# A change to a kernel

A Trainium2 kernel in raw Bass. Each change is traced through the code before it is run; then its result is given, and at the end why.

## The inputs

From the reference program:

~~~python
D_MODEL = 1024
BATCH = 1
SEQ = 1024
DEPTH = 2
GRID_W = 64
CTX_LEN = 256
RET_HEADS = 8
RET_DK = 64
RET_DV = 64
QK_WIDTH = RET_HEADS * RET_DK
RET_WIDTH = RET_HEADS * RET_DV
CONV_CH = 512
CONV_WIDTH = 31
MIX_WIDTH = RET_WIDTH + CONV_CH
D_FF = 4 * D_MODEL
CHUNK = 128
ROPE_BASE = 10000.0
LN_EPS = 1e-5
DEEPNORM_ALPHA = (2 * DEPTH) ** 0.25
DEEPNORM_BETA = (8 * DEPTH) ** -0.25
Q_OFF = 0
K_OFF = Q_OFF + QK_WIDTH
V_OFF = K_OFF + QK_WIDTH
G_OFF = V_OFF + RET_WIDTH
A_OFF = G_OFF + RET_WIDTH
B_OFF = A_OFF + CONV_CH
IN_WIDTH = B_OFF + CONV_CH
kernel_name = 'hybrid_retention_conformer_dit'
_drawn_inputs = setup_inputs
def setup_inputs(seed: int = 0) -> dict:
    key = jax.random.key(seed)
    ks = jax.random.split(key, 22)
    f32 = jnp.float32
    def nrm(k, shape, s):
        return jax.random.normal(k, shape, f32) * s
    base_rate = jnp.log(-jnp.log1p(-(2.0 ** (-5.0 - jnp.arange(RET_HEADS, dtype=f32)))))
    v_scale = jnp.ones((IN_WIDTH,), f32).at[V_OFF:G_OFF].set(DEEPNORM_BETA)
    return {
        'x': nrm(ks[0], (BATCH, SEQ, D_MODEL), 1.0),
        'c': nrm(ks[1], (BATCH, D_MODEL), 1.0),
        'ctx': nrm(ks[2], (BATCH, CTX_LEN, D_MODEL), 1.0),
        'c_ctx': nrm(ks[3], (D_MODEL,), 1.0),
        'w_ada': nrm(ks[4], (DEPTH, D_MODEL, 6 * D_MODEL), 0.5 * D_MODEL ** -0.5),
        'b_ada': nrm(ks[5], (DEPTH, 6 * D_MODEL), 0.01),
        'w_in': nrm(ks[6], (DEPTH, D_MODEL, IN_WIDTH), D_MODEL ** -0.5) * v_scale,
        'ret_log_rate_fwd': base_rate + nrm(ks[7], (DEPTH, RET_HEADS), 0.1),
        'ret_log_rate_bwd': base_rate + nrm(ks[8], (DEPTH, RET_HEADS), 0.1),
        'ret_gn_w': 1.0 + nrm(ks[9], (DEPTH, RET_WIDTH), 0.02),
        'ret_gn_b': nrm(ks[10], (DEPTH, RET_WIDTH), 0.02),
        'conv_w': nrm(ks[11], (DEPTH, CONV_WIDTH, CONV_CH), CONV_WIDTH ** -0.5),
        'conv_b': nrm(ks[12], (DEPTH, CONV_CH), 0.02),
        'conv_ln_w': 1.0 + nrm(ks[13], (DEPTH, CONV_CH), 0.02),
        'conv_ln_b': nrm(ks[14], (DEPTH, CONV_CH), 0.02),
        'w_out': nrm(ks[15], (DEPTH, MIX_WIDTH, D_MODEL), DEEPNORM_BETA * MIX_WIDTH ** -0.5),
        'ln1_w': 1.0 + nrm(ks[16], (DEPTH, D_MODEL), 0.02),
        'ln1_b': nrm(ks[17], (DEPTH, D_MODEL), 0.02),
        'w_ff1': nrm(ks[18], (DEPTH, D_MODEL, D_FF), D_MODEL ** -0.5),
        'w_ff2': nrm(ks[19], (DEPTH, D_FF, D_MODEL), DEEPNORM_BETA * D_FF ** -0.5),
        'ln2_w': 1.0 + nrm(ks[20], (DEPTH, D_MODEL), 0.02),
        'ln2_b': nrm(ks[21], (DEPTH, D_MODEL), 0.02),
    }
def setup_inputs(seed=0):
    import zlib
    import numpy as np
    out = dict(_drawn_inputs(seed))
    spreads = {}
    factors = {'b_ada': 6.312,
     'ret_log_rate_fwd': 22.648,
     'ret_log_rate_bwd': 22.712,
     'ret_gn_w': 41.925,
     'ret_gn_b': 41.938,
     'conv_b': 8.0,
     'conv_ln_w': 34.129,
     'conv_ln_b': 34.402}
    for name, (base, spread) in spreads.items():
        noise = np.random.default_rng([zlib.crc32(name.encode()), seed]).standard_normal(out[name].shape)
        drawn = base * np.exp(spread * noise) if base else spread * noise
        out[name] = jnp.asarray(drawn.astype(out[name].dtype))
    for name, factor in factors.items():
        out[name] = (out[name] * factor).astype(out[name].dtype)
    return out
~~~

## The kernel

This version passes the check below. Parts that the changes do not touch are left out, as marked.

~~~python
from contextlib import ExitStack
import numpy as np
import concourse.bass as bass
from concourse import mybir
from concourse.alu_op_type import AluOpType as ALU
F32 = mybir.dt.float32
F32R = mybir.dt.float32r
ACT = mybir.ActivationFunctionType
AX = mybir.AxisListType
P = 128
D = 1024
KT = D // P
DEPTH = 2
CTX_TILES, LAT_TILES = 2, 8
NT = CTX_TILES + LAT_TILES
# ... lines 16 to 25 left out
ALPHA = float((2 * DEPTH) ** 0.25)
# ... lines 27 to 34 left out
def tiles_of(layer):
    return list(range(0 if layer < DEPTH - 1 else CTX_TILES, NT))
def chunks_of(layer):
    lat = [(CTX_TILES, 4), (CTX_TILES + 4, 4)]
    return ([(0, CTX_TILES)] if layer < DEPTH - 1 else []) + lat
# ... lines 40 to 49 left out
def mix_in_plan(layer):
# ... lines 51 to 61 left out
        return max(n for n, st in enumerate(steps) if st[:2] == (kind, group[1]))
# ... lines 63 to 70 left out
    while n < len(steps) or posts or len(valued) < PAIRS * len(tiles) or pieces or finished or stored:
# ... lines 72 to 82 left out
        now = ready[:1] if ready and ready[0] in scored else []
# ... lines 84 to 119 left out
        room = 3 * width
# ... lines 121 to 162 left out
def layer_counts(l):
    n = len(tiles_of(l))
    runs = len(chunks_of(l))
    conv_steps, q_tiles, ret_steps = 4 * runs, PAIRS * NT, PAIRS * n
# ... lines 167 to 182 stand in the diff
        rot_part=4 * q_tiles, rot_done=2 * q_tiles,
        z_done=2 * n, z_read=2 * n)
# ... lines 185 to 195 left out
def build(nc, x, c, ctx, c_ctx, w_ada, b_ada, w_in, rate_f, rate_b, gn_w, gn_b, conv_w, conv_b,
          cln_w, cln_b, w_out, ln1_w, ln1_b, w_ff1, w_ff2, ln2_w, ln2_b, const_cols, const_rope, out):
    es = ExitStack()
    with es:
# ... lines 200 to 202 left out
        def sem(name):
            return es.enter_context(nc.semaphore(name))
# ... lines 205 to 208 left out
        x_d = nc.dram_tensor("residual_rows", (LAT_TILES * P, D), F32, kind="Internal").ap()
# ... lines 210 to 215 left out
        w_lo = sb("w_lo", [P, 4, UNIT], F32R)
# ... lines 217 to 223 stand in the diff
            state = [at]
# ... lines 225 to 235 left out
        keep = carver(0, KEEP)
        ident = keep(P)
        expo = keep(4)
        neg_half = keep(16)
# ... lines 240 to 247 left out
        modc = keep(4, 2, KT)
        bn = keep(2, 12)
        mv = keep(2, 2)
        rs = keep(2, 1)
        shift = keep(2, 1)
# ... lines 253 to 258 stand in the diff
        m = carver(XA, WORK)
# ... lines 260 to 288 left out
        ln1_rows = work[:, YA + P + 3 * D:YA + P + 5 * D].rearrange("p (a b) -> p a b", b=D)
# ... lines 290 to 294 left out
        ln2_rows = ada_whole
# ... lines 296 to 299 left out
        banks = [es.enter_context(nc.psum_tensor(f"bank{i}", [P, 512], F32)) for i in range(8)]
# ... lines 301 to 307 left out
        raw_in = [sem(f"raw_in{i}") for i in range(2)]
        w_high, w_ready, w_used = sem("w_high"), sem("w_ready"), sem("w_used")
        const_in, half_set = sem("const_in"), sem("half_set")
        cond_in, cond_ready = sem("cond_in"), sem("cond_ready")
        x_in = [sem(f"x_in{i}") for i in range(3)]
        ada_first_in = [sem(f"ada_first_in{i}") for i in range(8)]
# ... lines 314 to 320 stand in the diff
        def counted_before(l):
            base = {name: 0 for name in S}
            for before in range(l):
                for part in layer_counts(before):
                    for name, count in part.items():
                        base[name] += count
            return base
        BEFORE = [counted_before(l) for l in range(DEPTH)]
# ... lines 329 to 416 left out
        def split_low(pool, l, u):
            un = l * LAYER_UNITS + u
            pool.wait_ge(w_high, un + 1)
            s = slot_of(l, u)
            nc.gpsimd.tensor_tensor(slot(s, 1), raw[:, un % 2, :], slot(s, 0).bitcast(F32), ALU.subtract).then_inc(w_ready, 1)
# ... lines 422 to 425 left out
        def project(pe, l, u0, t, out_ps, first_tile, last_tile, done, part=slice(0, 512)):
# ... lines 427 to 443 left out
        N_IN0 = len(in_chunks(0, 0))
# ... lines 445 to 452 left out
        def last_block(l):
            chunks, T = chunks_of(l), tiles_of(l)
            seq = [("hidden", 0), ("hidden", 1)]
# ... lines 456 to 460 left out
        def by_vector(ln, j):
            return j % 2 == 1
        def beside_ln1(l):
            T, k, turns = tiles_of(l), 0, []
            items = in_chunks(l, 1)
# ... lines 466 to 472 stand in the diff
            return turns
# ... lines 474 to 481 left out
        def cond_of(t):
# ... lines 483 to 491 stand in the diff
            lat = 2 * REACH + CTX_TILES * P
            runs = [(CTX_TILES * P, 512, lat), (CTX_TILES * P + 512, 512, lat + 512)]
            return ([(0, CTX_TILES * P, 0)] if l < DEPTH - 1 else []) + runs
        def has_query(l, t):
            return t in tiles_of(l)
        def queries_before(l, q):
            return sum(has_query(l, i % NT) for i in range(q))
        def row_of(l, p, t):
            T = tiles_of(l)
# ... lines 501 to 503 left out
        def _(sp):
# ... lines 505 to 518 left out
                    sp.dma_start(ada_bias_rows(s, q), b_ada[l, j * D + q * 2 * P:j * D + (q + 1) * 2 * P].partition_broadcast(2)).then_inc(bias_in, 16)
            def modulation(l, which, done):
# ... lines 521 to 529 stand in the diff
                for i, r in enumerate((cln_w, cln_b)):
                    sp.dma_start(cln[:, i, :], r[l].rearrange("(k p) -> p k", p=P)).then_inc(S["conv_in"], 16)
                for ct in range(4):
                    sp.dma_start(cw[:, ct, :], conv_w[l, :, ct * P:(ct + 1) * P].rearrange("w p -> p w")).then_inc(S["conv_in"], 16)
# ... lines 534 to 539 left out
            sp.dma_start(X[:, 0:CTX_TILES, :], ctx.rearrange("a (t p) d -> p (a t) d", p=P)).then_inc(x_in[0], 16)
            for i, (t0, nt) in enumerate(chunks_of(DEPTH - 1)):
                rows_at = slice((t0 - CTX_TILES) * P, (t0 - CTX_TILES + nt) * P)
                sp.dma_start(X[:, t0:t0 + nt, :], x[0, rows_at, :].rearrange("(t p) d -> p t d", p=P)).then_inc(x_in[i + 1], 16)
            for l in range(DEPTH):
                s0, T = BEFORE[l], tiles_of(l)
                n = len(T)
                if l == 0:
# ... lines 548 to 559 stand in the diff
                    sp.wait_ge(mod_turned, ADA_FIRST)
                    ada_bias_load(ADA_FIRST)
                def rows_of(j):
                    t = T[j]
                    sp.dma_start(X[:, t, 0:512], o_d[l, t * P:(t + 1) * P, :]).then_inc(S["o_in"][j % 2], 16)
# ... lines 565 to 571 left out
                for a in plan:
                    if a[0] == "evac" and steps[a[1]][0] == "Q":
                        _, p, t = steps[a[1]]
# ... lines 575 to 578 left out
                    if a[0] == "values":
                        _, p, t, late = a
# ... lines 581 to 594 left out
                    if a[0] == "taps":
                        _, ct, a0, a1 = a
# ... lines 597 to 611 left out
                def residual(j):
                    t = T[j]
                    sp.wait_ge(S["mixtr_done"], s0["mixtr_done"] + j + 1)
                    if j >= 2:
                        sp.wait_ge(S["z_read"], s0["z_read"] + j - 1)
# ... lines 617 to 620 left out
                    else:
                        src = x[0, (t - CTX_TILES) * P:(t - CTX_TILES + 1) * P, :]
                    sp.dma_start(X[:, t, :], src).then_inc(S["res_in"][j % 2], 16)
                for i, r in enumerate((gn_w, gn_b)):
                    sp.dma_start(rows[:, i, :], r[l].partition_broadcast(P)).then_inc(S["rows_in"], 16)
# ... lines 626 to 631 stand in the diff
                    sp.wait_ge(S["mix_a"], s0["mix_a"] + j - 1)
                    gates_of(j)
                    residual(j - 2)
                residual(n - 2)
                residual(n - 1)
                for cd in range(2):
# ... lines 638 to 646 stand in the diff
                            sp.dma_start(ada_whole[:, i, :], w_ada[l + 1, (k + i) * P:(k + i + 1) * P, bass.ds(s * D, D)]).then_inc(piece_in, 32)
                    def ada_section(s, last):
# ... lines 649 to 675 left out
        def _(pe):
# ... lines 677 to 686 left out
            def transpose_step(l, which, j):
                s0, base = BEFORE[l], N_IN0 * which
                t0, n, k = in_chunks(l, which)[j]
# ... lines 690 to 697 left out
            for l in range(DEPTH):
# ... lines 699 to 702 left out
                def project_step(i):
# ... lines 704 to 710 left out
                    t0, nt = chunks_of(l)[t]
# ... lines 712 to 733 left out
                for a in plan:
# ... lines 735 to 759 left out
                    elif a[0] == "scores":
                        _, p, t, late = a
# ... lines 762 to 769 left out
                    elif a[0] == "values":
                        _, p, t, late = a
# ... lines 772 to 831 left out
                def hidden(b, ci, first, halves=(0, 1)):
                    t0, nt = chunks[ci]
# ... lines 834 to 900 left out
        def _(act):
# ... lines 902 to 915 left out
            def modulate_step(l, which, j):
                s0, base = BEFORE[l], N_IN0 * which
                t0, n, k = in_chunks(l, which)[j]
# ... lines 919 to 921 left out
                nc.scalar.activation(stream, stream, ACT.Identity,
                                     bias=modc[:, 2 * which, cd, k:k + 1], scale=modc[:, 2 * which + 1, cd, k:k + 1]).then_inc(S["mod_in"], 1)
            for l in range(DEPTH):
# ... lines 925 to 929 left out
                act.wait_ge(S["one_added"], s0["one_added"] + 1)
                for j in range(N_IN0):
                    if l == 0 and j in (KT, KT + 4):
                        load(l, 2 + (j > KT))
                    if l and j in (4, 12):
# ... lines 935 to 941 stand in the diff
                R = len(conv_ranges(l))
                act.wait_ge(S["zero_set"], s0["zero_set"] + 1)
                if l == 0:
                    ada_piece_load(ADA_FIRST, 0)
                for a in plan:
                    if a[0] == "load":
                        load(l, a[1])
                    elif a[0] == "ada_load":
                        _, s, k = a
# ... lines 951 to 957 stand in the diff
                        nc.scalar.activation(q_dec[:, :, 0], decay[:, 0, :], ACT.Exp, scale=expo[:, 0:1])
                        nc.scalar.activation(q_dec[:, :, 1], decay[:, 1, :], ACT.Exp, scale=expo[:, 1:2])
                        nc.scalar.activation(k_dec_raw[:, :, 0], decay[:, 0, :], ACT.Exp, scale=expo[:, 2:3])
                        nc.scalar.activation(k_dec_raw[:, :, 1], decay[:, 1, :], ACT.Exp, scale=expo[:, 3:4])
# ... lines 962 to 965 left out
                        act.wait_ge(S["mask_arg"], s0["mask_arg"] + 1)
                        nc.scalar.activation(masks, masks, ACT.Exp).then_inc(S["mask_exp"], 1)
                    elif a[0] == "evac":
# ... lines 969 to 979 left out
                        else:
# ... lines 981 to 983 left out
                            own = slice(0 if has_query(l, t) else P, 2 * P)
# ... lines 985 to 1008 left out
                    elif a[0] == "scores":
                        _, p, t, late = a
# ... lines 1011 to 1018 left out
                    elif a[0] == "values":
                        _, p, t, late = a
# ... lines 1021 to 1028 left out
                for st in range(n + 2):
# ... lines 1030 to 1034 left out
                    if j >= 0:
# ... lines 1036 to 1038 left out
                        for k in range(4):
                            turned = banks[1][:, k * P:(k + 1) * P]
# ... lines 1041 to 1053 left out
                    if 0 <= j < n:
                        act.wait_ge(S["cn_shift"], s0["cn_shift"] + j + 1)
                        nc.scalar.activation(X[:, T[j], 512:D], banks[4 + j % 2][:, :], ACT.Identity,
                                             bias=shift[:, j % 2, :], scale=rs[:, j % 2, :]).then_inc(S["cnorm"], 1)
# ... lines 1058 to 1062 left out
                load(l, IN_UNITS + OUT_UNITS + 1)
                act.wait_ge(S["one_added"], s0["one_added"] + 2)
# ... lines 1065 to 1070 stand in the diff
                HB, YB = 2 * len(chunks), 2 * n
                u0 = l * LAYER_UNITS + IN_UNITS + OUT_UNITS
                def hidden(b, j, first=False):
                    nt = chunks[j // 2][1]
# ... lines 1075 to 1077 left out
                    nc.scalar.activation(relu[:, j % 2, 0:nt * P], banks[j % 2][:, 0:nt * P], ACT.Relu).then_inc(S["relu_done"], 1)
# ... lines 1079 to 1093 left out
                for ci, (t0, nt) in enumerate(chunks):
                    if ci == 0:
                        load(l, IN_UNITS + OUT_UNITS + 2)
                    if ci == len(chunks) - 1:
                        for i in range(KT * ci, KT * (ci + 1)):
                            modulate_step(l, 1, i)
# ... lines 1100 to 1108 stand in the diff
                        hidden(b, j)
                    next_weights(b, [*rest_of(b + 1), mlp_unit_parts(l, b + 2, 0)])
                more = l + 1 < DEPTH
# ... lines 1112 to 1114 left out
                seq = last_block(l)
                for p in range(len(seq) + 1):
                    if p < len(seq) and seq[p][0] == "hidden":
                        hidden(NBLK - 1, seq[p][1])
                    if p and seq[p - 1][0] == "share":
                        normalise(l, "ln2", seq[p - 1][1])
                    if more and p - seq.index(("hidden", HB - 1)) in (0, 2):
# ... lines 1122 to 1127 stand in the diff
            pool.wait_ge(half_set, 1)
# ... lines 1129 to 1139 stand in the diff
                for a in plan:
                    if a[0] == "load":
                        split_low(pool, l, a[1])
                    elif a[0] == "evac" and steps[a[1]][0] == "Q":
                        _, p, t = steps[a[1]]
                        if q == 0:
                            pool.wait_ge(S["rope_in"], s0["rope_in"] + 32)
                            pool.wait_ge(S["kdec_done"], s0["kdec_done"] + 1)
# ... lines 1148 to 1175 left out
                for st in range(n + 1):
                    j = st - 1
                    if j >= 0:
# ... lines 1179 to 1186 left out
                        pool.wait_ge(S["silu_g"], s0["silu_g"] + j + 1)
                        nc.gpsimd.tensor_tensor(o, o, g_in[:, j % 2, :], ALU.mult).then_inc(S["mix_a"], 1)
                    if st < n:
                        pool.wait_ge(S["cn_var"], s0["cn_var"] + st + 1)
                        if st >= 2:
                            pool.wait_ge(S["cnorm"], s0["cnorm"] + st - 1)
                        nc.gpsimd.tensor_tensor(rs[:, st % 2, :], mv[:, st % 2, 1:2], neg_half[:, 0:1], ALU.pow).then_inc(S["cn_pow"], 1)
                        pool.wait_ge(S["gn_var"], s0["gn_var"] + st + 1)
                        nc.gpsimd.tensor_tensor(gstat[:, st % 2, 2 * HEADS:], gstat[:, st % 2, HEADS:2 * HEADS], neg_half[:, 0:HEADS], ALU.pow).then_inc(S["gn_pow"], 1)
                    if st in (1, 2):
# ... lines 1197 to 1223 stand in the diff
                    nc.gpsimd.tensor_tensor(raw[:, un % 2, :], raw[:, un % 2, :], gate2[:, 0, :], ALU.mult).then_inc(w_gated, 1)
                if l:
                    pool.wait_ge(S["gate2_in"], s0["gate2_in"] + 32)
                for u in (2, 3):
# ... lines 1228 to 1233 stand in the diff
                        if l and sl >= 2:
                            gate_weights(b, un)
                        pool.wait_ge(w_high, b * 4 + (un + 1))
                        nc.gpsimd.tensor_tensor(slot(mlp_slot(l, sl), 1), raw[:, un % 2, :], slot(mlp_slot(l, sl), 0).bitcast(F32), ALU.subtract).then_inc(w_ready, 1)
# ... lines 1238 to 1244 stand in the diff
            def link(ins):
                chained[0] += 1
                ins.then_inc(dve_chain, 1)
                dve.wait_ge(dve_chain, chained[0])
# ... lines 1249 to 1257 left out
            def split_step(l, which, j):
                s0, base = BEFORE[l], N_IN0 * which
                t0, n, k = in_chunks(l, which)[j]
                cols = slice(t0 * P, (t0 + n) * P)
                m32 = tr_bank(which, j)[:, 0:n * P]
                dve.wait_ge(S["mod_in"], s0["mod_in"] + base + j + 1)
                nc.vector.tensor_copy(x_hi[:, k, cols], m32).then_inc(S["hi_in"], 1)
                dve.wait_ge(S["hi_in"], s0["hi_in"] + base + j + 1)
                nc.vector.tensor_tensor(x_lo[:, k, cols], m32, x_hi[:, k, cols].bitcast(F32), ALU.subtract).then_inc(S["split_in"], 1)
            def row_stats(par, t, done):
                for half in range(2):
                    nc.vector.bn_stats(bn[:, par, 6 * half:6 * half + 6], X[:, t, half * 512:(half + 1) * 512]).then_inc(dve_chain, 1)
                chained[0] += 2
                dve.wait_ge(dve_chain, chained[0])
                link(nc.vector.bn_aggr(mv[:, par, :], bn[:, par, :]))
                nc.vector.tensor_scalar(mv[:, par, 1:2], mv[:, par, 1:2], EPS, None, ALU.add).then_inc(done, 1)
# ... lines 1274 to 1279 stand in the diff
                    xt = X[:, tiles_of(l)[j], :]
                    nc.vector.tensor_tensor(xt, xt, ln_rows[:, 0, :], ALU.mult).then_inc(S[ln + "_x"], 1)
            for l in range(DEPTH):
                s0, T = BEFORE[l], tiles_of(l)
                n = len(T)
                for s in range(0 if l else ADA_FIRST):
                    dve.wait_ge(mod_turned, s + 1)
                    turned = banks[s][:, 0:2 * P].rearrange("p (b q r) -> p b q r", b=2, r=32)[:, :, :, 0:2].rearrange("p b q c -> p c q b")
                    columns = modc[:, s, :, :].rearrange("p c (q b) -> p c q b", b=2)
                    last = nc.vector.tensor_scalar(columns, turned, float(s), None, ALU.add)
                if l == 0:
                    last.then_inc(S["one_added"], 1)
# ... lines 1292 to 1298 stand in the diff
                link(nc.vector.memset(u_t[:, :, UT - REACH:UT], 0.0))
                steps, plan = PLANS[l]
                qn, bs, as_ = ([sum(st[0] == kind for st in steps[:i]) for i in range(len(steps) + 1)] for kind in "QBA")
# ... lines 1302 to 1305 left out
                for a in plan:
                    if a[0] == "evac" and steps[a[1]][0] == "A":
                        i = a[1]
                        _, ct, r = steps[i]
                        t0, nt = chunks_of(l)[r]
# ... lines 1311 to 1321 left out
                        nc.vector.tensor_scalar(k_dec, k_dec_raw, K_SCALE, None, ALU.mult).then_inc(S["kdec_done"], 1)
# ... lines 1323 to 1331 left out
                    elif a[0] == "scan":
                        p = a[1]
                        base = 2 * NT * p
# ... lines 1335 to 1344 left out
                    elif a[0] == "scores":
                        _, p, t, late = a
# ... lines 1347 to 1351 left out
                    elif a[0] == "values":
                        _, p, t, late = a
# ... lines 1354 to 1369 left out
                    elif a[0] == "taps":
                        _, ct, a0, a1 = a
# ... lines 1372 to 1402 left out
                    nc.vector.scalar_tensor_tensor(X[:, T[j], 0:512], X[:, T[j], 0:512], ALPHA, z, ALU.mult, ALU.add).then_inc(S["z_read"], 1)
                def centre(j):
                    par = j % 2
                    o, mean, _, _ = heads_of(j)
# ... lines 1407 to 1409 left out
                    nc.vector.tensor_tensor(o, o, mean.unsqueeze(2).to_broadcast([P, HEADS, DK]), ALU.subtract).then_inc(S["gn_cent"], 1)
# ... lines 1411 to 1413 left out
                    nc.vector.tensor_scalar(mv[:, par, 1:2], mv[:, par, 1:2], EPS, None, ALU.add).then_inc(S["cn_var"], 1)
# ... lines 1415 to 1421 left out
                def variance(j):
                    _, _, var, _ = heads_of(j)
                    dve.wait_ge(S["sq_done"], s0["sq_done"] + j + 1)
                    link(nc.vector.tensor_reduce(var, sq.rearrange("p (h e) -> p h e", h=HEADS), AX.X, ALU.add))
                    nc.vector.tensor_scalar(var, var, 1.0 / DK, EPS, ALU.mult, ALU.add).then_inc(S["gn_var"], 1)
                def scale_heads(j):
                    o, _, _, rstd = heads_of(j)
                    dve.wait_ge(S["cn_pow"], s0["cn_pow"] + j + 1)
                    nc.vector.scalar_tensor_tensor(shift[:, j % 2, :], mv[:, j % 2, 0:1], -1.0, rs[:, j % 2, :], ALU.mult, ALU.mult).then_inc(S["cn_shift"], 1)
                    dve.wait_ge(S["gn_pow"], s0["gn_pow"] + j + 1)
                    nc.vector.tensor_tensor(o, o, rstd.unsqueeze(2).to_broadcast([P, HEADS, DK]), ALU.mult).then_inc(S["gn_norm"], 1)
# ... lines 1433 to 1435 left out
                for st in range(1, n + 4):
# ... lines 1437 to 1443 left out
                        low_part(st - 2)
# ... lines 1445 to 1452 stand in the diff
                        z = banks[2 + st % 2][:, :]
                        link(nc.vector.tensor_tensor(z, z, g_in[:, cond_of(T[st]), :], ALU.mult))
                        nc.vector.scalar_tensor_tensor(X[:, T[st], 512:D], X[:, T[st], 512:D], ALPHA, z, ALU.mult, ALU.add).then_inc(S["z_read"], 1)
                        dve.wait_ge(S["z_read"], s0["z_read"] + n + st + 1)
# ... lines 1457 to 1464 stand in the diff
                HB, YB = 2 * len(chunks), 2 * n
                def hidden(b, j, first):
                    t0, nt = chunks[j // 2]
                    cols = slice(t0 * P, (t0 + nt) * P)
                    w = nt * P
                    a32 = relu[:, j % 2, 0:w]
                    dve.wait_ge(S["relu_done"], s0["relu_done"] + b * HB + (j + 1))
                    nc.vector.tensor_tensor(a32, a32, a32, ALU.mult).then_inc(S["h_sq"], 1)
# ... lines 1473 to 1478 left out
                def share(b, first, tiles=range(n)):
                    for ti in tiles:
                        t = T[ti]
# ... lines 1482 to 1488 stand in the diff
                            dve.wait_ge(S["y_done"], s0["y_done"] + b * YB + (yi + 1))
                            gated = share_bank(l, yi)[:, :]
                            if not l:
                                nc.vector.tensor_tensor(gated, gated, gate2[:, cond_of(t), hc], ALU.mult).then_inc(S["y_gated"], 1)
                                dve.wait_ge(S["y_gated"], s0["y_gated"] + b * YB + (yi + 1))
                            nc.vector.tensor_tensor(X[:, t, hc], X[:, t, hc], gated, ALU.add).then_inc(S["y_read"], 1)
# ... lines 1495 to 1501 left out
                if l == 0:
                    with dve.Fori(0, 6) as s:
# ... lines 1504 to 1510 left out
                        for q in range(4):
                            row = ada_bias_rows(ADA_FIRST, q)
                            last = nc.vector.tensor_tensor(row, ps_ada[32 * q:32 * q + 2, 0:2 * P], row, ALU.add)
                        last.then_inc(ada_row, 1)
                with dve.Fori(1 if l else 13, NBLK - 1) as b:
                    for j in range(HB):
                        hidden(b, j, False)
# ... lines 1518 to 1525 stand in the diff
                    if p < len(seq) and seq[p][0] == "hidden":
                        hidden(NBLK - 1, seq[p][1], False)
                    elif p < len(seq):
                        ti = seq[p][1]
                        share(NBLK - 1, False, [ti])
                        dve.wait_ge(S["y_read"], s0["y_read"] + (NBLK - 1) * YB + 2 * (ti + 1))
                        row_stats(ti % 2, T[ti], S["ln2_var"])
# ... lines 1533 to 1539 stand in the diff
def kernel(**inputs):
    import concourse.bacc as bacc
# ... lines 1542 to 1550 left out
~~~

## The check

Each version is built for the chip and then run in the instruction-level simulator with its race detector on. The run must end, and the outputs must be finite and agree with the reference within bounds. A version can fail by a data race, a semaphore race, a deadlock, NaN or inf, wrong values, a read of memory that it has not written, or a refusal by the build. The simulator fills memory that was never written with NaN and refuses most reads of bytes that still belong to an earlier tile.

## Change 1, to the kernel above

~~~diff
--- before.py
+++ after.py
@@ -167,16 +167,15 @@
     t_in, t_mlp = (1 + runs if l else runs) * KT, runs * KT
     hidden, shares = 2 * runs * NBLK, 2 * n * NBLK
     each = {
-        1: "kdec_done mask_arg mask_exp zero_set",
         2: "dec_op one_added",
-        n: "scaled cvt_done cnorm cn_var cn_pow conv_aff gn_cent gn_var gn_pow gn_norm mix_a mixtr_done "
-           "cn_shift mix_hi mix_lo silu_g sq_done ln_var ln_pow ln_shift ln_act ln1_done ln2_var ln2_pow ln2_shift "
-           "ln2_act ln2_done",
-        n // 2: "ln_x ln_own ln2_x ln2_own",
+        n: "cvt_done cnorm cn_var cn_pow conv_aff gn_cent gn_var gn_pow gn_norm mix_a mixtr_done "
+           "cn_shift mix_hi mix_lo silu_g sq_done ln_var ln_pow ln_shift ln_act ln1_own ln1_done ln2_var ln2_pow ln2_shift "
+           "ln2_act",
+        1: "kdec_done mask_arg mask_exp zero_set rows_scaled",
     }
     counts = {name: k for k, names in each.items() for name in names.split()}
     counts.update(
-        small_in=96 if l else 32, mod2_in=64, conv_in=112, rope_in=32, rows_in=64, gate_in=64, gate2_in=32, ln2_in=32, cv_st=64,
+        small_in=128 if l else 32, mod2_in=96, ln2_done=LAT_TILES, ln2_own=LAT_TILES // 2 if l else LAT_TILES, ln2_x=LAT_TILES // 2 if l else 0, conv_in=112, rope_in=32, rows_in=64, gate_in=64, gate2_in=32, ln2_in=32, cv_st=64,
         tr_in=t_in + t_mlp, hi_in=t_in + t_mlp, mod_in=t_in + t_mlp, split_in=t_in + t_mlp, gn_aff=2 * n,
         proj_done=2 * conv_steps + q_tiles, post_evac=ret_steps,
         sig_done=conv_steps, glu_done=conv_steps, conv_op=4 * TAPS * runs, scan_op=2 * NT * PAIRS,
@@ -217,7 +216,7 @@
         h_hi = sb("h_hi", [P, 2, NTOK], F32R)
         h_lo = sb("h_lo", [P, 2, NTOK], F32R)
         raw = sb("raw", [P, 2, UNIT])
-        KEEP, Y_SIZE = 664, 6400
+        KEEP, Y_SIZE = 664 + 4 * KT, 6400
         WORK = KEEP + NT * D + Y_SIZE
         work = sb("work", [P, WORK])
         def carver(at, limit):
@@ -253,6 +252,8 @@
         cond = keep(KT, 2)
         cond_s = keep(KT, 2)
         gstat = keep(2, 3 * HEADS)
+        ln_cols = keep(2, KT)
+        ln_moved = keep(2, KT)
         XA = KEEP
         YA = XA + NT * D
         X = work[:, XA:YA].rearrange("p (t d) -> p t d", d=D)
@@ -314,7 +315,7 @@
         piece_in, bias_in = sem("piece_in"), sem("bias_in")
         ada_used, ada_row, ada_st, mod_turned = sem("ada_used"), sem("ada_row"), sem("ada_st"), sem("mod_turned")
         dve_chain, out_st, w_gated = sem("dve_chain"), sem("out_st"), sem("w_gated")
-        x_st = sem("x_st")
+        x_st = [sem(f"x_st{i}") for i in range(2)]
         counts, pairs = layer_counts(0)
         S = {name: sem(name) for name in counts}
         S.update({name: [sem(f"{name}{i}") for i in range(2)] for name in pairs})
@@ -466,7 +467,7 @@
             for turn in range(len(T) + 2):
                 turns.append([])
                 room = 8 if turn <= len(T) else KT * CTX_TILES * 2
-                while k < len(items) - KT and T.index(items[k][0] + items[k][1] - 1) + 4 <= turn and sum(items[i][1] for i in turns[-1]) < room:
+                while k < len(items) - KT and T.index(items[k][0] + items[k][1] - 1) + 2 <= turn and sum(items[i][1] for i in turns[-1]) < room:
                     turns[-1].append(k)
                     k += 1
             assert k == len(items) - KT
@@ -483,9 +484,9 @@
             return 1 if t < CTX_TILES else 0
         def ln_source_ready(eng, l, which, t_last):
             if which:
-                eng.wait_ge(S["ln1_done"], BEFORE[l]["ln1_done"] + tiles_of(l).index(t_last) + 1)
+                eng.wait_ge(S["ln_act"], BEFORE[l]["ln_act"] + tiles_of(l).index(t_last) + 1)
             elif l:
-                eng.wait_ge(S["ln2_done"], BEFORE[l - 1]["ln2_done"] + tiles_of(l - 1).index(t_last) + 1)
+                eng.wait_ge(S["ln2_act"], BEFORE[l - 1]["ln2_act"] + tiles_of(l - 1).index(t_last) + 1)
             else:
                 eng.wait_ge(x_in[[CTX_TILES - 1, CTX_TILES + 3, NT - 1].index(t_last)], 16)
         def conv_ranges(l):
@@ -521,9 +522,14 @@
                 for i, sec in enumerate((0, 1, 3, 4)[2 * which:2 * which + 2]):
                     for cd in range(2):
                         sp.dma_start(modc[:, 2 * which + i, cd, :], ada_d[l, cd, sec * D:(sec + 1) * D].rearrange("(k p) -> p k", p=P)).then_inc(done, 16)
+            def norm_columns(w, b, done):
+                for i, r in enumerate((w, b)):
+                    sp.dma_start(ln_cols[:, i, :], r.rearrange("(k p) -> p k", p=P)).then_inc(done, 16)
             def small_loads(l):
                 if l:
                     modulation(l, 0, S["small_in"])
+                    sp.wait_ge(S["one_added"], BEFORE[l - 1]["one_added"] + 2)
+                    norm_columns(ln2_w[l - 1], ln2_b[l - 1], S["small_in"])
                 for d, rate in enumerate((rate_f, rate_b)):
                     sp.dma_start(decay[:, d, :], rate[l].partition_broadcast(P)).then_inc(S["small_in"], 16)
                 sp.dma_start(cb, conv_b[l].rearrange("(k p) -> p k", p=P)).then_inc(S["conv_in"], 16)
@@ -548,12 +554,13 @@
                     small_loads(l)
                 else:
                     for i, (t0, nt) in enumerate(chunks_of(DEPTH - 1)):
-                        ln_source_ready(sp, l, 0, t0 + nt - 1)
+                        sp.wait_ge(S["ln2_done"], BEFORE[l - 1]["ln2_done"] + t0 + nt - CTX_TILES)
                         rows_at = slice((t0 - CTX_TILES) * P, (t0 - CTX_TILES + nt) * P)
-                        sp.dma_start(x_d[rows_at, :].rearrange("(t p) d -> p t d", p=P), X[:, t0:t0 + nt, :]).then_inc(x_st, 16)
+                        sp.dma_start(x_d[rows_at, :].rearrange("(t p) d -> p t d", p=P), X[:, t0:t0 + nt, :]).then_inc(x_st[i], 16)
                 sp.wait_ge(S["split_in"], s0["split_in"] + N_IN0)
                 if l:
-                    sp.wait_ge(x_st, 32)
+                    for i in range(2):
+                        sp.wait_ge(x_st[i], 16)
                 sp.dma_start(dist, const_cols[:, P:3 * P].rearrange("p (a b) -> p a b", b=P)).then_inc(S["rope_in"], 16)
                 sp.dma_start(rope, const_rope).then_inc(S["rope_in"], 16)
                 if l == 0:
@@ -626,6 +633,9 @@
                 for cd in range(2):
                     sp.dma_start(gate_row[:, cd, :], ada_d[l, cd, 2 * D:2 * D + 512].partition_broadcast(P)).then_inc(S["rows_in"], 16)
                 modulation(l, 1, S["mod2_in"])
+                if l:
+                    sp.wait_ge(S["one_added"], s0["one_added"] + 1)
+                norm_columns(ln1_w[l], ln1_b[l], S["mod2_in"])
                 for j in range(2, n):
                     sp.wait_ge(S["cvt_done"], s0["cvt_done"] + j - 1)
                     rows_of(j)
@@ -638,9 +648,10 @@
                     sp.dma_start(g_in[:, cd, :], ada_d[l, cd, 2 * D + 512:3 * D].partition_broadcast(P)).then_inc(S["gate_in"], 16)
                 for i, r in enumerate((ln1_w, ln1_b)):
                     sp.dma_start(ln1_rows[:, i, :], r[l].partition_broadcast(P)).then_inc(S["gate_in"], 16)
-                sp.wait_ge(S["ln1_done"], s0["ln1_done"] + n)
+                sp.wait_ge(S["z_read"], s0["z_read"] + 2 * n)
                 for cd in range(2):
                     sp.dma_start(gate2[:, cd, :], ada_d[l, cd, 5 * D:6 * D].partition_broadcast(P)).then_inc(S["gate2_in"], 16)
+                sp.wait_ge(S["ln1_done"], s0["ln1_done"] + n)
                 if l + 1 < DEPTH:
                     def ada_pair(s, k):
                         for i in range(2):
@@ -935,7 +946,8 @@
                         load(l, 2 + (j > 4))
                     modulate_step(l, 0, j)
                 if l:
-                    act.wait_ge(x_st, 32)
+                    for i in range(2):
+                        act.wait_ge(x_st[i], 16)
                 act.wait_ge(S["split_in"], s0["split_in"] + N_IN0)
                 steps, plan = PLANS[l]
                 qn, bs, as_ = ([sum(st[0] == kind for st in steps[:i]) for i in range(len(steps) + 1)] for kind in "QBA")
@@ -951,7 +963,7 @@
                         act.wait_ge(ada_used, KT * s + k)
                         ada_piece_load(s, k)
                     elif a[0] == "masks":
-                        act.wait_ge(S["small_in"], s0["small_in"] + (96 if l else 32))
+                        act.wait_ge(S["small_in"], s0["small_in"] + (128 if l else 32))
                         nc.scalar.activation(decay, decay, ACT.Exp).then_inc(S["dec_op"], 1)
                         act.wait_ge(S["dec_op"], s0["dec_op"] + 1)
                         act.wait_ge(const_in, 32)
@@ -1065,6 +1077,9 @@
                 for turn, steps_now in enumerate(beside_ln1(l)):
                     if 1 <= turn <= n:
                         normalise(l, "ln", turn - 1)
+                    if turn == 2:
+                        act.wait_ge(S["gate_in"], s0["gate_in"] + 64)
+                        nc.scalar.activation(ln1_rows, ln1_rows, ACT.Copy, scale=ALPHA).then_inc(S["rows_scaled"], 1)
                     for i in steps_now:
                         modulate_step(l, 1, i)
                 chunks = chunks_of(l)
@@ -1100,9 +1115,6 @@
                         load(l, IN_UNITS + OUT_UNITS + 3)
                     hidden(0, 2 * ci, True)
                     hidden(0, 2 * ci + 1, True)
-                    act.wait_ge(S["tr_in"], s0["tr_in"] + N_IN0 + KT * (ci + 1))
-                    for t in range(t0, t0 + nt):
-                        nc.scalar.activation(X[:, t, :], X[:, t, :], ACT.Copy, scale=ALPHA).then_inc(S["scaled"], 1)
                 next_weights(0, [*rest_of(1), mlp_unit_parts(l, 2, 0)])
                 with act.Fori(1, NBLK - 2) as b:
                     for j in range(HB):
@@ -1122,6 +1134,10 @@
                         load(l + 1, (p - seq.index(("hidden", HB - 1))) // 2)
         @block.gpsimd
         def _(pool):
+            def norm_rows(t, done_before, ln_rows, own, base, done):
+                nc.gpsimd.tensor_tensor(X[:, t, :], X[:, t, :], ln_rows[:, 0, :], ALU.mult).then_inc(own, 1)
+                pool.wait_ge(own, base + done_before + 1)
+                nc.gpsimd.tensor_tensor(X[:, t, :], X[:, t, :], ln_rows[:, 1, :], ALU.add).then_inc(done, 1)
             nc.gpsimd.memset(ada_b[0], 0.0)
             nc.gpsimd.memset(ada_b[1], 0.0)
             nc.gpsimd.memset(neg_half, -0.5).then_inc(half_set, 1)
@@ -1129,11 +1145,19 @@
             for l in range(DEPTH):
                 s0, T = BEFORE[l], tiles_of(l)
                 n = len(T)
-                for u in range(2 if l else 0, 4):
-                    split_low(pool, l, u)
+                if not l:
+                    for u in range(4):
+                        split_low(pool, l, u)
+                for ci in range(2 if l else 0):
+                    pool.wait_ge(S["tr_in"], s0["tr_in"] + KT * (ci + 1))
+                    for i in range(4):
+                        norm_rows(CTX_TILES + 4 * ci + i, 4 * ci + i, ln2_rows, S["ln2_own"], BEFORE[0]["ln2_own"], S["ln2_done"])
+                        if ci == 0 and i % 2:
+                            split_low(pool, l, 2 + i // 2)
                 pool.wait_ge(S["split_in"], s0["split_in"] + N_IN0)
                 if l:
-                    pool.wait_ge(x_st, 32)
+                    for i in range(2):
+                        pool.wait_ge(x_st[i], 16)
                 nc.gpsimd.memset(diag_both, 0.0).then_inc(S["zero_set"], 1)
                 steps, plan = PLANS[l]
                 q = 0
@@ -1197,27 +1221,26 @@
                         split_low(pool, l, IN_UNITS + 3 + st)
                 for u in range(6, 10):
                     split_low(pool, l, IN_UNITS + u)
-                def layer_norm_part(ln, done, ln_rows):
-                    for st in range(n + 2):
-                        if st < n:
-                            pool.wait_ge(S[ln + "_var"], s0[ln + "_var"] + st + 1)
-                            if st >= 2:
-                                pool.wait_ge(S[ln + "_act"], s0[ln + "_act"] + st - 1)
-                            nc.gpsimd.tensor_tensor(rs[:, st % 2, :], mv[:, st % 2, 1:2], neg_half[:, 0:1], ALU.pow).then_inc(S[ln + "_pow"], 1)
-                        if st >= 2:
-                            j = st - 2
-                            xt = X[:, T[j], :]
-                            if by_vector(ln, j):
-                                pool.wait_ge(S[ln + "_x"], s0[ln + "_x"] + sum(by_vector(ln, i) for i in range(j + 1)))
-                            else:
-                                pool.wait_ge(S[ln + "_act"], s0[ln + "_act"] + j + 1)
-                                nc.gpsimd.tensor_tensor(xt, xt, ln_rows[:, 0, :], ALU.mult).then_inc(S[ln + "_own"], 1)
-                                pool.wait_ge(S[ln + "_own"], s0[ln + "_own"] + j // 2 + 1)
-                            nc.gpsimd.tensor_tensor(xt, xt, ln_rows[:, 1, :], ALU.add).then_inc(done, 1)
-                        if ln == "ln2" and l + 1 < DEPTH and st in (5, 8):
-                            split_low(pool, l + 1, (st - 5) // 3)
-                pool.wait_ge(S["gate_in"], s0["gate_in"] + 64)
-                layer_norm_part("ln", S["ln1_done"], ln1_rows)
+                def norm_power(ln, st):
+                    pool.wait_ge(S[ln + "_var"], s0[ln + "_var"] + st + 1)
+                    if st >= 2:
+                        pool.wait_ge(S[ln + "_act"], s0[ln + "_act"] + st - 1)
+                    nc.gpsimd.tensor_tensor(rs[:, st % 2, :], mv[:, st % 2, 1:2], neg_half[:, 0:1], ALU.pow).then_inc(S[ln + "_pow"], 1)
+                def ln1_tile(j):
+                    ci = next(i for i, (t0, nt) in enumerate(chunks_of(l)) if t0 <= T[j] < t0 + nt)
+                    pool.wait_ge(S["tr_in"], s0["tr_in"] + N_IN0 + KT * (ci + 1))
+                    norm_rows(T[j], j, ln1_rows, S["ln1_own"], s0["ln1_own"], S["ln1_done"])
+                turns = beside_ln1(l)
+                turned = [max(t for t, now in enumerate(turns) if KT * ci + KT - 1 in now) for ci in range(len(chunks_of(l)) - 1)]
+                tiles_turned = [turned[ci] for ci, (_, nt) in enumerate(chunks_of(l)[:-1]) for _ in range(nt)]
+                taken = 0
+                for turn in range(n):
+                    norm_power("ln", turn)
+                    if turn == 3:
+                        pool.wait_ge(S["rows_scaled"], s0["rows_scaled"] + 1)
+                    if taken < len(tiles_turned) and tiles_turned[taken] < turn:
+                        ln1_tile(taken)
+                        taken += 1
                 u0 = l * LAYER_UNITS + IN_UNITS + OUT_UNITS
                 def gate_weights(b, un):
                     pool.wait_ge(raw_in[un % 2], b * 64 + 32 * (un // 2 + 1))
@@ -1228,6 +1251,8 @@
                     if l:
                         gate_weights(0, u0 + u)
                     split_low(pool, l, IN_UNITS + OUT_UNITS + u)
+                for j in range(taken, n):
+                    ln1_tile(j)
                 def mlp_block(b, units):
                     for sl in range(units):
                         un = u0 + 4 + sl
@@ -1238,7 +1263,22 @@
                 with pool.Fori(0, NBLK - 1) as b:
                     mlp_block(b, 4)
                 pool.wait_ge(S["ln2_in"], s0["ln2_in"] + 32)
-                layer_norm_part("ln2", S["ln2_done"], ln2_rows)
+                for st in range(n + 2):
+                    if st < n:
+                        norm_power("ln2", st)
+                    if l + 1 < DEPTH:
+                        if st in (5, 8):
+                            split_low(pool, l + 1, (st - 5) // 3)
+                    elif st >= 2:
+                        j = st - 2
+                        xt = X[:, T[j], :]
+                        if by_vector("ln2", j):
+                            pool.wait_ge(S["ln2_x"], s0["ln2_x"] + sum(by_vector("ln2", i) for i in range(j + 1)))
+                        else:
+                            pool.wait_ge(S["ln2_act"], s0["ln2_act"] + j + 1)
+                            nc.gpsimd.tensor_tensor(xt, xt, ln2_rows[:, 0, :], ALU.mult).then_inc(S["ln2_own"], 1)
+                            pool.wait_ge(S["ln2_own"], s0["ln2_own"] + j // 2 + 1)
+                        nc.gpsimd.tensor_tensor(xt, xt, ln2_rows[:, 1, :], ALU.add).then_inc(S["ln2_done"], 1)
         @block.vector
         def _(dve):
             chained = [0]
@@ -1274,6 +1314,13 @@
             def ln_shift(l, j, ln):
                 dve.wait_ge(S[ln + "_pow"], BEFORE[l][ln + "_pow"] + j + 1)
                 nc.vector.scalar_tensor_tensor(shift[:, j % 2, :], mv[:, j % 2, 0:1], -1.0, rs[:, j % 2, :], ALU.mult, ALU.mult).then_inc(S[ln + "_shift"], 1)
+            def fold_norm(which):
+                moved, scale = modc[:, 2 * which, :, :], modc[:, 2 * which + 1, :, :]
+                w, b = (ln_cols[:, i, :].unsqueeze(1).to_broadcast([P, 2, KT]) for i in range(2))
+                link(nc.vector.tensor_scalar(scale, scale, 1.0, None, ALU.add))
+                link(nc.vector.tensor_tensor(ln_moved, scale, b, ALU.mult))
+                link(nc.vector.tensor_tensor(moved, moved, ln_moved, ALU.add))
+                nc.vector.tensor_tensor(scale, scale, w, ALU.mult).then_inc(S["one_added"], 1)
             def ln_weight(l, j, ln, ln_rows):
                 if by_vector(ln, j):
                     dve.wait_ge(S[ln + "_act"], BEFORE[l][ln + "_act"] + j + 1)
@@ -1292,7 +1339,7 @@
                 for j in range(N_IN0):
                     split_step(l, 0, j)
                 if l:
-                    dve.wait_ge(x_st, 32)
+                    dve.wait_ge(x_st[0], 16)
                 nc.vector.memset(u_t[:, :, 0:REACH], 0.0)
                 mid = REACH + CTX_TILES * P
                 nc.vector.memset(u_t[:, :, mid:mid + 2 * REACH], 0.0)
@@ -1445,8 +1492,8 @@
                     if st < n:
                         variance(st)
                 dve.wait_ge(S["gate_in"], s0["gate_in"] + 64)
-                dve.wait_ge(S["mod2_in"], s0["mod2_in"] + 64)
-                nc.vector.tensor_scalar(modc[:, 3, :, :], modc[:, 3, :, :], 1.0, None, ALU.add).then_inc(S["one_added"], 1)
+                dve.wait_ge(S["mod2_in"], s0["mod2_in"] + 96)
+                fold_norm(1)
                 for st, steps_now in enumerate(beside_ln1(l)):
                     if st < n:
                         dve.wait_ge(S["z_done"], s0["z_done"] + n + st + 1)
@@ -1457,8 +1504,6 @@
                         row_stats(st % 2, T[st], S["ln_var"])
                     if 1 <= st <= n:
                         ln_shift(l, st - 1, "ln")
-                    if st >= 2:
-                        ln_weight(l, st - 2, "ln", ln1_rows)
                     for i in steps_now:
                         split_step(l, 1, i)
                 chunks = chunks_of(l)
@@ -1482,7 +1527,7 @@
                         if first:
                             if ti == 0:
                                 dve.wait_ge(S["gate2_in"], s0["gate2_in"] + 32)
-                            dve.wait_ge(S["scaled"], s0["scaled"] + ti + 1)
+                            dve.wait_ge(S["ln1_done"], s0["ln1_done"] + ti + 1)
                         for half in range(2):
                             yi = 2 * ti + half
                             hc = slice(half * 512, (half + 1) * 512)
@@ -1518,8 +1563,8 @@
                     share(b, False)
                 if l + 1 < DEPTH:
                     s1 = BEFORE[l + 1]
-                    dve.wait_ge(S["small_in"], s1["small_in"] + 96)
-                    nc.vector.tensor_scalar(modc[:, 1, :, :], modc[:, 1, :, :], 1.0, None, ALU.add).then_inc(S["one_added"], 1)
+                    dve.wait_ge(S["small_in"], s1["small_in"] + 128)
+                    fold_norm(0)
                 dve.wait_ge(S["ln2_in"], s0["ln2_in"] + 32)
                 seq = last_block(l)
                 for p in range(len(seq) + 2):
@@ -1533,7 +1578,8 @@
                     if 0 < p <= len(seq) and seq[p - 1][0] == "share":
                         ln_shift(l, seq[p - 1][1], "ln2")
                     if p > 1 and seq[p - 2][0] == "share":
-                        ln_weight(l, seq[p - 2][1], "ln2", ln2_rows)
+                        if l == DEPTH - 1:
+                            ln_weight(l, seq[p - 2][1], "ln2", ln2_rows)
 INPUTS = ["x", "c", "ctx", "c_ctx", "w_ada", "b_ada", "w_in", "ret_log_rate_fwd", "ret_log_rate_bwd",
           "ret_gn_w", "ret_gn_b", "conv_w", "conv_b", "conv_ln_w", "conv_ln_b", "w_out", "ln1_w", "ln1_b",
           "w_ff1", "w_ff2", "ln2_w", "ln2_b"]
~~~

### Trace

1. Hunks in order.
- `layer_counts`: drops `scaled`, `ln_x`, `ln_own`; adds `ln1_own`, `rows_scaled`; `small_in` 128, `mod2_in` 96; `ln2_done`, `ln2_own`, `ln2_x` get new counts.
- `KEEP` grows by 4*KT; `ln_cols` and `ln_moved` are carved.
- `x_st` becomes two semaphores.
- `beside_ln1` moves two turns earlier.
- `ln_source_ready` waits for `ln_act`/`ln2_act`.
- SP: `norm_columns`, x_d stores on `ln2_done`, a moved `gate2` load.
- ACT: both `x_st` waits, `small_in` 128, `ln1_rows` scaled by ALPHA at turn 2, the X scaling removed.
- Pool: `norm_rows`, layer-1 ln2 rows, `norm_power`, `ln1_tile`, a new ln2 loop.
- DVE: `fold_norm`, only `x_st[0]`, `ln_weight` for "ln" removed, `share` waits for `ln1_done`.

2. Arithmetic. Formerly modulation took x = z*w + b. `fold_norm` makes scale = 1+s, `ln_moved` = (1+s)*b, adds that to the shift, then scale *= w. That gives z*w*(1+s) + b*(1+s) + shift, the same value. Every hand-over inside is `link`ed; the last operation increments `one_added`. Shapes: `moved` is [P,2,KT], and `ln_cols[:, i, :]` is broadcast to [P,2,KT]. This agrees.

3. Residual. ACT scales both `ln1_rows` by ALPHA, so Pool writes ALPHA*(z*w+b), which is what the removed Copy gave. For ln2 the rows stay unscaled, and `x_d` gets z*w+b, to which the later `ALPHA` multiply applies. This agrees.

4. Space. `keep(2, KT)` twice is 32 columns; 4*KT = 32. SBUF growth is 128 bytes per partition.

5. DMA counts. Layer 1 `small_in`: modulation 4*16 = 64, columns 32, rates 32, in all 128. `mod2_in`: 64+32 = 96. Both match the waits.

6. Can `ln_cols` be overwritten before it is read? `one_added` runs 1 (layer 0 columns), 2 (`fold_norm(1)`), 3 (`fold_norm(0)`), 4. The ln2 columns wait for BEFORE[0]+2 = 2, and layer 1's ln1 columns wait for 2+1 = 3. Each overwrite follows its reader's last use, and the first load precedes the first read through `mod2_in`.

7. `beside_ln1`, layer 0, ten tiles: chunk 0 has 8 items of width 2, last index 1, so turn 3 takes four and turn 4 four. Chunk 1 has last index 5, allowed from turn 7, two items per turn: 7, 8, 9, 10. The assert holds. Layer 1, eight tiles: chunk 0 in turns 5 to 8. The assert holds again.

8. Is a transpose at turn t too early for its tile? Tile t-2 is normalised by ACT in turn t-1, with the power from Pool in its turn t-2 and the shift from DVE in turn t-1. The wait on `ln_act` at index+1 covers the write, and no later turn is needed.

9. Pool's `ln1_tile`, layer 0: `turned` = [4, 10], `tiles_turned` = [4,4,10,10,10,10]. Tile 0 goes at turn 5, tile 1 at turn 6; the rest follow after the loop. Each waits `tr_in` at N_IN0 + 8*(ci+1), so PE has read that chunk of X. Does Pool stall something PE needs for turn 4? `norm_power` 0 to 5 are already issued at turn 5, so the turn-4 transposes and their modulate and split steps can finish. `rows_scaled` is awaited at turn 3; ACT's turn 2 needs only powers 0 and 1. No cycle. In layer 1 `turned` = [8], so no tile is taken in the loop and all eight follow.

10. Pool after the loop: `split_low` for units 2 and 3 precedes the remaining tiles. In layer 1 it waits for `gate2_in`, whose load formerly waited for `ln1_done`; that would now be a cycle. The load was moved to wait for `z_read` at 2n instead, which comes from DVE alone. ACT loads unit 2 at ci 0 and unit 3 in the same chunk loop, without a wait on `ln1_done`. DVE's `share` does wait for it; the printed lines show no path from those loads back to a share.

11. Does `gate2` overlap `ln1_rows`, still in use then? The address of `gate2` is left out. `ada_whole` keeps its `ln1_done` wait, which fits that buffer being the one sharing space with the rows; `z_read` fits `gate2` lying over `g_in`. Nothing printed contradicts this.

12. `norm_rows` is two Pool operations in place. The Trainium skill's GPSIMD page says consecutive Pool instructions do not form a barrier between cores; the `own` wait between them, at base+done_before+1, orders these. For ln1 the base is s0 (0, then 10). For layer 0's ln2 the base is 0 and rises to 8; layer 1 uses s0 = 8 with j//2+1, matching counts 8 and 4.

13. Layer-1 start. Pool waits `tr_in` at s0 + 8*(ci+1), then rewrites latent tiles 2–5, then 6–9. This is right only if `in_chunks(1, 0)` lists the two latent chunks before the context chunk. Layer 1 has 24 steps, `(1 + runs) * KT`; the list's definition is left out. Context first would make Pool rewrite tiles PE has not transposed. The written pairing of `CTX_TILES + 4 * ci` with ci+1, beside the ci over all chunks in `ln1_tile`, suits latent first with the context appended, but the text does not prove it.

14. Deadlock there? Pool waits for `w_high` of unit 3 at i = 3; ACT loads unit 3 at j = 12, depending on transposes, ACT, DVE and Pool's splits of units 0 and 1, which its ln2 loop has already issued. `ln2_act` comes from ACT with Pool's powers already issued. SP waits for `ln2_done` 4 and 8 = t0+nt-2; Pool supplies them.

15. Does DVE write X too early with only `x_st[0]`? The printed memsets touch `u_t`, 2*1340 = 2680 columns; if it begins near XA it ends inside tile 2 (3072 columns). `x_st[0]` covers tiles 2–5, and the context tiles are not stored. ACT, Pool and SP wait for both stores before their overwrites. The offset is left out.

16. `ln2_rows` is read in layer 1. The next printed overwrites there come after the x_st waits, so `ln2_done` precedes them. `ln2_x` is 0 in layer 0, and `ln_weight` runs only in the last layer; this agrees.

17. Weighing: counts, folding and ordering close. The riskiest access is Pool's in-place rewrite of X at layer 1, closed by the `tr_in` wait provided the latent chunks come first. The forecast is a pass, with a data race there as the main alternative.

Verdict before the run: it passes the check (chance of passing: 70 in 100).

### Result

The version passed the check.

## Why change 1 passed

A near version failed with a semaphore race:

~~~text
SemaphoreRace: SP (I-569) increments semaphore 129:x_st from 16 to 32 and is not ordered after DVE (I-17140)'s wait for it >= 16, which can be met by SP (I-567) (incremented it to 16) and also by this update: on hardware the wait may pass after either.
~~~

From that version to this one:

~~~diff
--- before.py
+++ after.py
@@ -316,5 +316,5 @@
         ada_used, ada_row, ada_st, mod_turned = sem("ada_used"), sem("ada_row"), sem("ada_st"), sem("mod_turned")
         dve_chain, out_st, w_gated = sem("dve_chain"), sem("out_st"), sem("w_gated")
-        x_st = sem("x_st")
+        x_st = [sem(f"x_st{i}") for i in range(2)]
         counts, pairs = layer_counts(0)
         S = {name: sem(name) for name in counts}
@@ -557,8 +557,9 @@
                         sp.wait_ge(S["ln2_done"], BEFORE[l - 1]["ln2_done"] + t0 + nt - CTX_TILES)
                         rows_at = slice((t0 - CTX_TILES) * P, (t0 - CTX_TILES + nt) * P)
-                        sp.dma_start(x_d[rows_at, :].rearrange("(t p) d -> p t d", p=P), X[:, t0:t0 + nt, :]).then_inc(x_st, 16)
+                        sp.dma_start(x_d[rows_at, :].rearrange("(t p) d -> p t d", p=P), X[:, t0:t0 + nt, :]).then_inc(x_st[i], 16)
                 sp.wait_ge(S["split_in"], s0["split_in"] + N_IN0)
                 if l:
-                    sp.wait_ge(x_st, 32)
+                    for i in range(2):
+                        sp.wait_ge(x_st[i], 16)
                 sp.dma_start(dist, const_cols[:, P:3 * P].rearrange("p (a b) -> p a b", b=P)).then_inc(S["rope_in"], 16)
                 sp.dma_start(rope, const_rope).then_inc(S["rope_in"], 16)
@@ -946,5 +947,6 @@
                     modulate_step(l, 0, j)
                 if l:
-                    act.wait_ge(x_st, 32)
+                    for i in range(2):
+                        act.wait_ge(x_st[i], 16)
                 act.wait_ge(S["split_in"], s0["split_in"] + N_IN0)
                 steps, plan = PLANS[l]
@@ -1155,5 +1157,6 @@
                 pool.wait_ge(S["split_in"], s0["split_in"] + N_IN0)
                 if l:
-                    pool.wait_ge(x_st, 32)
+                    for i in range(2):
+                        pool.wait_ge(x_st[i], 16)
                 nc.gpsimd.memset(diag_both, 0.0).then_inc(S["zero_set"], 1)
                 steps, plan = PLANS[l]
@@ -1337,5 +1340,5 @@
                     split_step(l, 0, j)
                 if l:
-                    dve.wait_ge(x_st, 16)
+                    dve.wait_ge(x_st[0], 16)
                 nc.vector.memset(u_t[:, :, 0:REACH], 0.0)
                 mid = REACH + CTX_TILES * P
~~~

The version holds because each store of the residual rows has its own semaphore: `.then_inc(x_st[i], 16)`. The easiest place to break was DVE's early start: it now proceeds after the first store alone, `dve.wait_ge(x_st[0], 16)`, while SP, ACT and Pool wait for both.

In the near version both stores incremented one `x_st`, and DVE waited for 16. The message names SP (I-567), which brought it to 16, and SP (I-569), which took it from 16 to 32, against DVE (I-17140): the wait may pass after either. The rule comes from the message. The Trainium skill's DMA page gives the chip's reason: a DMA posts up to 16 separate increments, so two DMAs in flight on one semaphore can fill a count before the first has landed, and the page's remedy is a semaphore for each in-flight one. SP issues the second store after a wait for `ln2_done`, not after the first store's completion, so both may be in flight.

Before the change, all four engines waited for 32, the full total of both stores, so no subset could meet it. With the split, only one store can meet `x_st[0]` at 16. The memory side passed in the simulator; the offset of `u_t` is not printed.

The trace in hindsight. The forecast was right. Step 15 came nearest: it asked whether DVE writes too early with only `x_st[0]`, but treated memory alone and never asked which store can meet the wait, the point the near version's run turns on. Its address is a guess on a left-out offset. False in step 10, as an argument against a cycle: "which comes from DVE alone"; the increments of `z_read` are DVE's, but those operations wait for `z_done`, and the loop waits for `ln_pow` in `ln_shift` and for `mod_in` in `split_step`, so Pool and ACT feed it. Steps 11 and 13 rest on left-out lines, the place of `gate2` and the order of `in_chunks`. The pass settles both for the simulator, and the absence of a deadlock in steps 9, 10 and 14.

To carry over. When a change lets one engine wait for only the first of several DMAs on a shared semaphore, check whether a later DMA's increments can also meet that count; a wait for the full total does not show the problem.
